# A change to a kernel

A Trainium2 kernel in raw Bass. Each change is traced through the code before it is run; then its result is given, and at the end why.

## The inputs

From the reference program:

~~~python
D_MODEL = 1024
BATCH = 1
SEQ = 1024
DEPTH = 1
DEC_BATCH = 1
DEC_SEQ = 64
PAST_LEN = 1024
CHUNK = 64
NORM_EPS = 1e-6
LOG_FLOOR = 1e-30
HG_HEADS = 4
HG_DK = 128
HG_DV = 128
HG_KW = HG_HEADS * HG_DK
HG_W = HG_HEADS * HG_DV
GLA_HEADS = 4
GLA_DK = 64
GLA_DV = 128
GLA_KW = GLA_HEADS * GLA_DK
GLA_W = GLA_HEADS * GLA_DV
GLA_GATE_RANK = 16
GLA_GATE_NORM = 16.0
IN_SPLITS = (HG_KW, HG_KW, HG_W, HG_W, GLA_KW, GLA_KW, GLA_W, GLA_W, GLA_GATE_RANK, D_MODEL, D_MODEL)
IN_COLS = sum(IN_SPLITS)
N_GROUPS = 4
EXPERTS_PER_GROUP = 8
N_EXPERTS = N_GROUPS * EXPERTS_PER_GROUP
TOPK_IN_GROUP = 2
D_EXPERT = 512
MOE_BLOCK = 128
kernel_name = 'hybrid_hgrn2_gla_hmoe_stream_step'
_drawn_inputs = setup_inputs
def setup_inputs(seed: int = 0) -> dict:
    key = jax.random.key(seed)
    ks = jax.random.split(key, 32)
    f32 = jnp.float32
    def nrm(k, shape, scale):
        return jax.random.normal(k, shape, f32) * scale
    D = D_MODEL
    return {
        'x_prompt': nrm(ks[0], (BATCH, SEQ, D), 1.0),
        'x_sample': nrm(ks[1], (DEC_BATCH, DEC_SEQ, D), 1.0),
        'c_prompt': nrm(ks[2], (BATCH, D), 1.0),
        'c_sample': nrm(ks[3], (DEC_BATCH, D), 1.0),
        'state_hgrn': nrm(ks[4], (DEPTH, DEC_BATCH, HG_HEADS, HG_DK, HG_DV), 0.5),
        'state_gla': nrm(ks[5], (DEPTH, DEC_BATCH, GLA_HEADS, GLA_DK, GLA_DV), 2.0),
        'w_ada': nrm(ks[6], (DEPTH, D, 6 * D), 0.5 * D ** -0.5),
        'b_ada': nrm(ks[7], (DEPTH, 6 * D), 0.02),
        'norm_mix': 1.0 + nrm(ks[8], (DEPTH, D), 0.02),
        'norm_ffn': 1.0 + nrm(ks[9], (DEPTH, D), 0.02),
        'w_in': nrm(ks[10], (DEPTH, D, IN_COLS), D ** -0.5),
        'hg_lb': nrm(ks[11], (DEPTH, HG_KW), 0.5),
        'hg_onorm': 1.0 + nrm(ks[12], (DEPTH, HG_DV), 0.02),
        'w_gk2': nrm(ks[13], (DEPTH, GLA_GATE_RANK, GLA_KW), GLA_GATE_RANK ** -0.5),
        'b_gk': nrm(ks[14], (DEPTH, GLA_KW), 0.1),
        'gla_onorm': 1.0 + nrm(ks[15], (DEPTH, GLA_DV), 0.02),
        'w_br_a': nrm(ks[16], (DEPTH, HG_W, D), HG_W ** -0.5),
        'w_br_b': nrm(ks[17], (DEPTH, GLA_W, D), GLA_W ** -0.5),
        'w_out': nrm(ks[18], (DEPTH, D, D), D ** -0.5),
        'w_rg': nrm(ks[19], (DEPTH, D, N_GROUPS), D ** -0.5),
        'b_rg': nrm(ks[20], (DEPTH, N_GROUPS), 0.01),
        'w_re': nrm(ks[21], (DEPTH, D, N_EXPERTS), D ** -0.5),
        'b_re': nrm(ks[22], (DEPTH, N_EXPERTS), 0.01),
        'w_e_gate': nrm(ks[23], (DEPTH, N_EXPERTS, D, D_EXPERT), D ** -0.5),
        'w_e_up': nrm(ks[24], (DEPTH, N_EXPERTS, D, D_EXPERT), D ** -0.5),
        'w_e_down': nrm(ks[25], (DEPTH, N_EXPERTS, D_EXPERT, D), D_EXPERT ** -0.5),
        'norm_final': 1.0 + nrm(ks[26], (D,), 0.02),
    }
def setup_inputs(seed=0):
    import zlib
    import numpy as np
    out = dict(_drawn_inputs(seed))
    spreads = {}
    factors = {'state_hgrn': 8.0,
     'norm_ffn': 5.388,
     'hg_onorm': 8.0,
     'gla_onorm': 8.0,
     'b_rg': 8.0,
     'b_re': 8.0,
     'norm_final': 2.776}
    for name, (base, spread) in spreads.items():
        noise = np.random.default_rng([zlib.crc32(name.encode()), seed]).standard_normal(out[name].shape)
        drawn = base * np.exp(spread * noise) if base else spread * noise
        out[name] = __import__('jax').numpy.asarray(drawn.astype(out[name].dtype))
    for name, factor in factors.items():
        out[name] = (out[name] * factor).astype(out[name].dtype)
    return out
~~~

## The kernel

This version passes the check below. Parts that the changes do not touch are left out, as marked.

~~~python
from contextlib import ExitStack
import numpy as np
import concourse.bass as bass
from concourse import mybir
F32 = mybir.dt.float32
F32R = mybir.dt.float32r
BF16 = mybir.dt.bfloat16
I32 = mybir.dt.int32
U32 = mybir.dt.uint32
ALU = mybir.AluOpType
ACT = mybir.ActivationFunctionType
AX = mybir.AxisListType
P = 128
D = 1024
# ... lines 15 to 17 left out
T = T_PROMPT + T_SAMPLE
NT = T_PROMPT // P
TILES = [(i * P, P) for i in range(NT)] + [(T_PROMPT, T_SAMPLE)]
COLS = [(0, 364), (364, 364), (728, 360)]
# ... lines 22 to 29 left out
HALVES = (64, 32, 16, 8, 4, 2, 1)
NL = len(HALVES)
START = 20
def after(n):
    return n + START
# ... lines 35 to 74 left out
def condition(nc, a, mod_d, h_hi, h_lo, ident):
# ... lines 76 to 78 left out
    with Stage(nc, "c") as s:
# ... lines 80 to 87 left out
        scale = s.sb("scale", [P, KD, 2])
# ... lines 89 to 119 left out
        def _(sp):
# ... lines 121 to 124 left out
            for j in range(NA):
# ... lines 126 to 128 left out
                for t in {1: (0,), 2: (1,), 3: (2,)}.get(j, (j - 1,) if 4 <= j <= NT + 1 else ()):
                    src, n = rows_of(t)
# ... lines 131 to 151 left out
        def _(act):
            nc.scalar.preload_act_table_set("natural_log_exp_and_others")
            bias = a["b_ada"].rearrange("l (j r c) -> l j r c", r=4, c=P)
            for r in range(4):
                for g in range(2):
                    act.dma_start(b_ada[32 * r + g:32 * r + g + 1], bias[:, :, r, :]).then_inc(bias_in, 16)
            act.wait_ge(small_in, landed(3))
            nc.scalar.activation(c_tmp[:, :], c_rows[:, :], ACT.Abs).then_inc(c_act, 1)
            act.wait_ge(c_act, after(1))
            nc.scalar.activation(c_tmp[:, :], c_tmp[:, :], ACT.Exp, scale=-1.0).then_inc(c_act, 1)
            act.wait_ge(c_act, after(2))
            nc.scalar.activation(c_tmp[:, :], c_tmp[:, :], ACT.Ln, bias=1.0).then_inc(c_act, 1)
            act.wait_ge(c_dve, after(1))
            nc.scalar.activation(c_sig[:, :], c_sig[:, :], ACT.Exp).then_inc(c_act, 1)
            act.wait_ge(eps_ready, after(1))
            def normalise(t):
                src, n = rows_of(t)
# ... lines 169 to 174 left out
                nc.scalar.activation(junk[0:n, :], x[0:n, t % 4, :], ACT.Square, scale=float(D) ** -0.5,
                                     accum_out=q[:, 0:1]).then_inc(sumsq, 1)
                act.wait_ge(sumsq, after(t + 1))
                nc.scalar.activation(q[:, 1:2], q[:, 0:1], ACT.Ln, bias=eps[0:n, :]).then_inc(rstd_act, 1)
                act.wait_ge(rstd_act, after(2 * t + 1))
                nc.scalar.activation(q[:, 2:3], q[:, 1:2], ACT.Exp, scale=-0.5).then_inc(rstd_act, 1)
            def modulate(t):
# ... lines 182 to 187 left out
                for k in range(KD):
                    m = nc.scalar.activation(hf[:, t % 2, k, 0:n], p_x[:, t % 2, k, 0:n], ACT.Identity,
                                             scale=scale[:, k, g:g + 1], bias=shift[:, k, g:g + 1])
# ... lines 191 to 199 left out
        def _(dve):
            dve.wait_ge(c_act, after(3))
            nc.vector.scalar_tensor_tensor(out=c_sig[:, :], in0=c_rows[:, :], scalar=0.0, in1=c_tmp[:, :],
                                           op0=ALU.min, op1=ALU.subtract).then_inc(c_dve, 1)
# ... lines 204 to 228 left out
            def low_half(t):
                t0, n = TILES[t]
                dve.wait_ge(hi_done, after(t + 1))
                nc.vector.tensor_tensor(h_lo[:, :, t0:t0 + n], hf[:, t % 2, :, 0:n],
                                        h_hi[:, :, t0:t0 + n].bitcast(F32), ALU.subtract).then_inc(lo_done, 1)
# ... lines 234 to 240 left out
            nc.vector.scalar_tensor_tensor(out=scale[:, :, :], in0=turned[:, KD:2 * KD, :], scalar=1.0,
# ... lines 242 to 285 left out
def mixers(nc, a, h_hi, h_lo, ident, mix_d, gate_d, outs, consts):
    UNITS = [("gla", 0), ("gla", 1), ("hg", 0), ("hg", 1), ("hg", 2), ("hg", 3)]
    NU, NC = len(UNITS), len(COLS)
    SUB = [2 if kind == "gla" else 1 for kind, _ in UNITS]
    NS = [(NT + 1) * n for n in SUB]
    HG = [kind == "hg" for kind, _ in UNITS]
    NX = [4 if kind == "gla" else 2 for kind, _ in UNITS]
    AX_ = [2 if kind == "gla" else 1 for kind, _ in UNITS]
    def total(per, u):
        return sum(per[:u])
    N_HG = [total([int(x) for x in HG], u) for u in range(NU + 1)]
    J0, X0, H0, G0 = ([total(per, u) for u in range(NU + 1)] for per in (NS, [NT * n for n in SUB], SUB, NX))
    N_GLA = [u - N_HG[u] for u in range(NU + 1)]
    def column(u, name):
        kind, i = UNITS[u]
        if kind == "hg":
            return {"z": Z_HG, "q": Q_HG, "v0": V_HG, "g0": G_HG, "x0": GATE_A + i * P, "x1": GATE_A + i * P + P}[name] + i * P
# ... lines 303 to 305 left out
    def first(u):
        return ["z"] if HG[u] else ["logit", "k"]
    def middle(u):
        return ["q"] + [f"x{n}" for n in range(AX_[u])] + [f"v{n}" for n in range(SUB[u])] + [f"g{n}" for n in range(SUB[u])]
    def filling(u):
        nxt = [(u + 1, name) for name in first(u + 1)] if u + 1 < NU else []
        return nxt + [(u, f"x{n}") for n in range(AX_[u], NX[u])]
    order = [(0, name) for name in first(0)]
    for u_ in range(NU):
        order += [(u_, name) for name in middle(u_)] + filling(u_)
    loads = [b for b in order if b[1] != "logit"]
    group = {b: i * NC for i, b in enumerate(order)}
# ... lines 318 to 324 stand in the diff
        w_hi, w_lo = s.sb("w_hi", [P, 2, KD, P], F32R), s.sb("w_lo", [P, 2, KD, P], F32R)
        k = [s.sb(f"k{i}", [P, T]) for i in range(2)]
        q, b, t1, tg = s.sb("q", [P, T]), s.sb("b", [P, T]), s.sb("t1", [P, T]), s.sb("tg", [P, T])
        x = [s.sb(f"x{i}", [P, T]) for i in range(2)]
        v, g = [s.sb(f"v{i}", [P, T]) for i in range(2)], [s.sb(f"g{i}", [P, T]) for i in range(2)]
        lev = s.sb("lev", [P, NL, T])
# ... lines 331 to 333 left out
        diag, sc = s.sb("diag", [P, 2, NL, 64]), s.sb("sc", [P, 2, P])
# ... lines 335 to 343 left out
        proj_done, proj_kept = s.sem("proj_done"), s.sem("proj_kept")
        z_act, z_dve, k_exp, b_done = s.sem("z_act"), s.sem("z_dve"), s.sem("k_exp"), s.sem("b_done")
# ... lines 346 to 348 left out
        g_act, g_dve, x_act, x_dve = s.sem("g_act"), s.sem("g_dve"), s.sem("x_act"), s.sem("x_dve")
# ... lines 350 to 355 left out
        o_scaled, o_ready, o_out = s.sem("o_scaled"), s.sem("o_ready"), [s.sem(f"o_out{i}") for i in range(2)]
# ... lines 357 to 359 left out
        def kept(u, name):
            return after(group[u, name] + NC)
        def out_landed(u, sub):
            return landed(sum(1 for n in SUB[:u] if n > sub))
# ... lines 364 to 375 left out
        def _(pool):
# ... lines 377 to 379 left out
            nc.gpsimd.tensor_tensor(lr_lo[:, :, :], lr_w[:, :, :], lr_hi[:, :, :].bitcast(F32), ALU.subtract).then_inc(lr_split, 1)
            for n in range(len(loads)):
                pool.wait_ge(w_in[n % 2], landed(n // 2 + 1))
                if n >= 2:
                    pool.wait_ge(proj_done, after(group[loads[n - 2]] + NC))
                nc.gpsimd.tensor_copy(w_hi[:, n % 2], w[:, n % 2]).then_inc(w_hi_done, 1)
                pool.wait_ge(w_hi_done, after(n + 1))
                nc.gpsimd.tensor_tensor(w_lo[:, n % 2], w[:, n % 2], w_hi[:, n % 2].bitcast(F32), ALU.subtract).then_inc(w_lo_done, 1)
        @block.tensor
        def _(pe):
            def project(u, name, c):
                c0, n = COLS[c]
                e = group[u, name] + c
                pe.wait_ge(proj_kept, after(e - 1))
                if name == "logit":
# ... lines 395 to 405 left out
            def turn(u, i):
# ... lines 407 to 409 left out
                for sub in range(SUB[u]):
                    m = nc.tensor.transpose(p_tok[0:n, (1 + sub) * P:(2 + sub) * P], v[sub][:, t0:t0 + n], ident[:, :])
                m.then_inc(tok_turned, 1)
            def scores(u, j):
                i, sub = divmod(j, SUB[u])
                t0, n = TILES[i]
                ch = slice(sub * (P // SUB[u]), (sub + 1) * (P // SUB[u]))
                pe.wait_ge(sc_masked, after(J0[u] + j - 1))
                pe.wait_ge(cross_ready, after(X0[u] + min(j, NT * SUB[u]) - 1))
                for l in range(NL):
# ... lines 420 to 424 left out
                if n == P:
                    m = nc.tensor.matmul(p_sc[0:64, j % 2, NL * 64:NL * 64 + 64], lev[ch, 0, t0:t0 + 64],
                                         lev[ch, 0, t0 + 64:t0 + P], start=True, stop=True)
                m.then_inc(sc_done, 1)
            def outputs(u, j):
                i, sub = divmod(j, SUB[u])
                t0, n = TILES[i]
                ch = slice(sub * (P // SUB[u]), (sub + 1) * (P // SUB[u]))
# ... lines 433 to 443 left out
                pe.wait_ge(cross_ready, after(X0[u] + min(j + 1, NT * SUB[u])))
# ... lines 445 to 447 left out
            def mean_square(u, sub, c):
                c0, n = COLS[c]
                pe.wait_ge(o_sq, after(H0[u] + sub + 1))
                pe.wait_ge(rstd_ln, after((H0[u] + sub) * NC + c))
                nc.tensor.matmul(p_tok[:, 0:n], mean[:, :], t1[:, c0:c0 + n], start=True, stop=True).then_inc(ms_done, 1)
# ... lines 453 to 459 left out
                m.then_inc(lr_done, 1)
            pe.wait_ge(lr_kept, after(NC))
            for name in first(0):
                for c in range(NC):
                    project(0, name, c)
            for u in range(NU):
# ... lines 466 to 477 stand in the diff
                pe.wait_ge(rstd_ln, after(H0[u] * NC))
                turn(u, 0)
                scores(u, 0)
                for j in range(NS[u]):
                    if j + 1 < NS[u]:
                        if (j + 1) % SUB[u] == 0:
                            turn(u, (j + 1) // SUB[u])
                        scores(u, j + 1)
                    for (of, name), c in filled(u, j):
                        project(of, name, c)
                    outputs(u, j)
            for c in range(NC):
                mean_square(NU - 1, 0, c)
        @block.scalar
        def _(act):
            nc.scalar.preload_act_table_set("natural_log_exp_and_others")
            def keep(u, name, c):
                c0, n = COLS[c]
                e = group[u, name] + c
                if name[0] == "x" and c == 0:
                    xi = G0[u] + int(name[1])
                    act.wait_ge(gate_out[xi % 2], landed(xi // 2))
                if name[0] == "v" and c == 0:
                    act.wait_ge(o_out[int(name[1])], out_landed(u, int(name[1])))
                if name[0] == "g" and c == 0:
                    act.wait_ge(o_ready, after(H0[u]))
                act.wait_ge(proj_done, after(e + 1))
                dst = {"z": k[u % 2], "k": k[u % 2], "q": q, "logit": b, "v0": v[0], "v1": v[1], "g0": g[0], "g1": g[1]}.get(name)
                if dst is None:
                    dst = x[xi_of(u, name) % 2]
                if name == "logit":
                    i = UNITS[u][1]
                    nc.scalar.activation(dst[:, c0:c0 + n], p_proj[:, e % 2, 0:n], ACT.Identity, bias=b_gk[:, i:i + 1]).then_inc(proj_kept, 1)
                elif name == "q" and not HG[u]:
                    nc.scalar.activation(dst[:, c0:c0 + n], p_proj[:, e % 2, 0:n], ACT.Copy, scale=float(GLA_DK) ** -0.5).then_inc(proj_kept, 1)
                else:
# ... lines 514 to 530 stand in the diff
            def query(u):
                act.wait_ge(proj_kept, kept(u, "q"))
                log_one_plus(q, qe, q_act, 4 * N_HG[u])
            def query_exp(u):
                act.wait_ge(q_dve, after(2 * N_HG[u] + 1))
                nc.scalar.activation(qe[:, :], qe[:, :], ACT.Exp).then_inc(q_act, 1)
            def level(u, l):
                end = T_PROMPT if HALVES[l] == 64 else T
                act.wait_ge(lev_diff, after(2 * (u * NL + l) + 2))
                nc.scalar.activation(lev[:, l, 0:end], lev[:, l, 0:end], ACT.Exp).then_inc(lev_exp, 1)
            def ends(u):
                act.wait_ge(ke_diff, after(2 * u + 2))
                nc.scalar.activation(ke[:, :], ke[:, :], ACT.Exp).then_inc(ke_exp, 1)
                if HG[u]:
                    act.wait_ge(q_dve, after(2 * N_HG[u] + 2))
                nc.scalar.activation(qe[:, :], b[:, :], ACT.Exp).then_inc(eb_done, 1)
                nc.scalar.activation(eb_last[:, u % 2, 0:NT], b[:, P - 1:T_PROMPT:P], ACT.Exp).then_inc(eb_done, 1)
                nc.scalar.activation(eb_last[:, u % 2, NT:NT + 1], b[:, T - 1:T], ACT.Exp).then_inc(eb_done, 1)
# ... lines 549 to 559 stand in the diff
                act.wait_ge(x_dve, after(xi + 1))
                nc.scalar.activation(x[xi % 2][:, :], x[xi % 2][:, :], ACT.Exp).then_inc(x_act, 1)
                act.wait_ge(x_act, after(4 * xi + 4))
                act.dma_start(gate_d[2 * i + n_ if HG[u] else KD + 4 * i + n_], x[xi % 2][:, :]).then_inc(gate_out[xi % 2], 16)
            def gate_g(u, sub):
                temp_free(u, AX_[u], sub)
                act.wait_ge(proj_kept, kept(u, f"g{sub}"))
                log_one_plus(g[sub], tg, g_act, 4 * (H0[u] + sub))
            def gate_g_exp(u, sub):
                act.wait_ge(g_dve, after(2 * (H0[u] + sub) + 1))
                nc.scalar.activation(tg[:, :], tg[:, :], ACT.Exp).then_inc(g_act, 1)
            def keep_output(u, j):
                i, sub = divmod(j, SUB[u])
# ... lines 573 to 575 left out
            def keep_tok(u, i):
                t0, n = TILES[i]
                act.wait_ge(tok_turned, after(u * (NT + 1) + i + 1))
                act.wait_ge(u_done, after(J0[u] + (i - 1) * SUB[u]))
                nc.scalar.activation(tok[0:n, i % 2, 0:1 + SUB[u], :], p_tok[0:n, 0:(1 + SUB[u]) * P].rearrange("p (a c) -> p a c", c=P),
                                     ACT.Copy).then_inc(tok_kept, 1)
            def square(u, sub):
                act.wait_ge(o_kept, after(J0[u + 1]))
                act.wait_ge(b_done, after((NT + 1) * min(u + 2, NU)))
                act.wait_ge(o_scaled, after(H0[u] + sub))
                nc.scalar.activation(t1[:, :], v[sub][:, :], ACT.Square).then_inc(o_sq, 1)
            def rstd_part(u, sub, c):
                c0, n = COLS[c]
                act.wait_ge(ms_done, after((H0[u] + sub) * NC + c + 1))
                nc.scalar.activation(t1[:, c0:c0 + n], p_tok[:, 0:n], ACT.Ln, bias=eps[:, :]).then_inc(rstd_ln, 1)
            def rstd(u, sub):
                act.wait_ge(rstd_ln, after((H0[u] + sub + 1) * NC))
                nc.scalar.activation(t1[:, :], t1[:, :], ACT.Exp, scale=-0.5).then_inc(rstd_done, 1)
            def output_out(u, sub):
                kind, i = UNITS[u]
                act.wait_ge(o_ready, after(H0[u] + sub + 1))
                act.dma_start(mix_d[i if HG[u] else HG_HEADS + 2 * i + sub], v[sub][:, :]).then_inc(o_out[sub], 16)
            def states_out(u):
                kind, i = UNITS[u]
                prompt, sample = outs[kind]
                for dst, slot, last in ((prompt, 0, NT), (sample, 3, NT + 1)):
                    act.wait_ge(state_ready, after(u * (NT + 1) + last))
                    act.dma_start(dst[i * P:(i + 1) * P, :], state[:, slot, :]).then_inc(state_out, 16)
            for c, (c0, n) in enumerate(COLS):
                act.wait_ge(lr_done, after(c + 1))
                nc.scalar.activation(lr[:, c0:c0 + n], p_tok[0:RANK, 0:n], ACT.Copy).then_inc(lr_kept, 1)
            act.wait_ge(lr_in, landed(3))
            for name in first(0):
# ... lines 609 to 670 stand in the diff
                        gate_x_out(u, 1)
                    if name == "g0":
                        gate_g(u, 0)
                    if name == "g1":
                        gate_g(u, 1)
                act.wait_ge(state_ready, after(u * (NT + 1)))
                act.dma_start(state[:, 2, :], starts[kind][i * P:(i + 1) * P, :]).then_inc(state_in, 16)
                for j in range(NS[u]):
                    if j % SUB[u] == 0:
                        keep_tok(u, j // SUB[u])
                    if j:
                        keep_output(u, j - 1)
                    if j == 0:
# ... lines 684 to 707 stand in the diff
            for sub in range(2):
                act.wait_ge(o_out[sub], out_landed(NU, sub))
                act.wait_ge(gate_out[sub], landed(G0[NU] // 2))
# ... lines 711 to 730 stand in the diff
            def halves(ap, h):
                end = T_PROMPT if h == 64 else T
                return ap[:, 0:end].rearrange("p (n c h) -> p n c h", c=2, h=h), end // (2 * h)
            def level_diff(u, l):
                h = HALVES[l]
                bb, m = halves(b, h)
                ll, _ = halves(lev[:, l], h)
                r = bb[:, :, 0, h - 1:h].broadcast_to([P, m, h])
                V.tensor_tensor(ll[:, :, 0, :], r, bb[:, :, 0, :], ALU.subtract).then_inc(lev_diff, 1)
                V.tensor_tensor(ll[:, :, 1, :], bb[:, :, 1, :], r, ALU.subtract).then_inc(lev_diff, 1)
            def ends_diff(u):
                for c0, n, m in ((0, P, NT), (T_PROMPT, T_SAMPLE, 1)):
                    bb = b[:, c0:c0 + n * m].rearrange("p (m n) -> p m n", n=n)
                    V.tensor_tensor(ke[:, c0:c0 + n * m].rearrange("p (m n) -> p m n", n=n),
                                    bb[:, :, n - 1:n].broadcast_to([P, m, n]), bb, ALU.subtract).then_inc(ke_diff, 1)
            def query_low(u):
                dve.wait_ge(q_act, after(4 * N_HG[u] + 3))
                V.scalar_tensor_tensor(out=qe[:, :], in0=q[:, :], scalar=0.0, in1=qe[:, :],
                                       op0=ALU.min, op1=ALU.subtract).then_inc(q_dve, 1)
            def query_scale(u):
                dve.wait_ge(q_act, after(4 * N_HG[u] + 4))
                V.scalar_tensor_tensor(out=q[:, :], in0=q[:, :], scalar=float(HG_DK) ** -0.5, in1=qe[:, :],
                                       op0=ALU.mult, op1=ALU.mult).then_inc(q_dve, 1)
                dve.wait_ge(q_dve, after(2 * N_HG[u] + 2))
            def level_keys(u, l):
                ll, _ = halves(lev[:, l], HALVES[l])
                kk, _ = halves(k[u % 2], HALVES[l])
                dve.wait_ge(lev_exp, after(u * NL + l + 1))
                V.tensor_tensor(ll[:, :, 0, :], ll[:, :, 0, :], kk[:, :, 0, :], ALU.mult).then_inc(lev_half, 1)
            def level_queries(u, l):
                ll, _ = halves(lev[:, l], HALVES[l])
                qq, _ = halves(q, HALVES[l])
                V.tensor_tensor(ll[:, :, 1, :], ll[:, :, 1, :], qq[:, :, 1, :], ALU.mult).then_inc(lev_ready, 1)
            def ends(u):
                dve.wait_ge(ke_exp, after(u + 1))
                V.tensor_tensor(ke[:, :], ke[:, :], k[u % 2][:, :], ALU.mult).then_inc(ends_ready, 1)
                dve.wait_ge(eb_done, after(3 * u + 3))
                V.tensor_tensor(qe[:, :], qe[:, :], q[:, :], ALU.mult).then_inc(ends_ready, 1)
            def gate_x(u, n_):
                xi = G0[u] + n_
                dve.wait_ge(x_act, after(4 * xi + 3))
                V.scalar_tensor_tensor(out=x[xi % 2][:, :], in0=x[xi % 2][:, :], scalar=0.0, in1=tg[:, :],
                                       op0=ALU.min, op1=ALU.subtract).then_inc(x_dve, 1)
            def gate_g(u, sub):
                dve.wait_ge(g_act, after(4 * (H0[u] + sub) + 3))
                V.scalar_tensor_tensor(out=tg[:, :], in0=g[sub][:, :], scalar=0.0, in1=tg[:, :],
                                       op0=ALU.min, op1=ALU.subtract).then_inc(g_dve, 1)
            def gate_g_scale(u, sub):
                dve.wait_ge(g_act, after(4 * (H0[u] + sub) + 4))
                V.tensor_tensor(g[sub][:, :], g[sub][:, :], tg[:, :], ALU.mult).then_inc(g_dve, 1)
            def output(u, sub):
                onorm = consts["onorm_hg" if HG[u] else "onorm_gla"]
                dve.wait_ge(rstd_done, after(H0[u] + sub + 1))
                V.tensor_tensor(v[sub][:, :], v[sub][:, :], t1[:, :], ALU.mult).then_inc(o_scaled, 1)
                dve.wait_ge(o_scaled, after(H0[u] + sub + 1))
                dve.wait_ge(g_dve, after(2 * (H0[u] + sub) + 2))
                V.scalar_tensor_tensor(out=v[sub][:, :], in0=v[sub][:, :], scalar=onorm[:, 0:1], in1=g[sub][:, :],
                                       op0=ALU.mult, op1=ALU.mult).then_inc(o_ready, 1)
            def mask(u, j):
                i, sub = divmod(j, SUB[u])
                n = TILES[i][1]
                dve.wait_ge(sc_done, after(J0[u] + j + 1))
                V.tensor_tensor(diag[0:n, j % 2], p_sc[0:n, j % 2, 0:NL * 64].rearrange("p (l t) -> p l t", t=64),
# ... lines 794 to 796 left out
                if n == P:
                    V.tensor_copy(sc[0:64, j % 2, 64:P], p_sc[0:64, j % 2, NL * 64:NL * 64 + 64]).then_inc(cross_ready, 1)
# ... lines 799 to 802 left out
            def advance(u, j):
                i, sub = divmod(j, SUB[u])
                if sub != SUB[u] - 1:
                    return
                of, to = (i % 2, (i + 1) % 2) if i < NT else (2, 3)
                dve.wait_ge(u_done, after(J0[u] + j + 1))
                dve.wait_ge(state_ready, after(u * (NT + 1) + i))
                if i == NT:
                    dve.wait_ge(state_in, landed(u + 1))
                V.scalar_tensor_tensor(out=state[:, to, :], in0=state[:, of, :], scalar=eb_last[:, u % 2, i:i + 1],
# ... lines 813 to 819 stand in the diff
                dve.wait_ge(sc_done, after(J0[u]))
                dve.wait_ge(u_done, after(J0[u]))
                for l in range(NL):
                    level_diff(u, l)
                    if l == 3:
                        ends_diff(u)
                if HG[u]:
# ... lines 827 to 850 stand in the diff
                    gate_g_scale(u, 0)
                dve.wait_ge(state_out, landed(2 * u))
                V.memset(state[:, 0, :], 0.0).then_inc(state_zero, 1)
                gate_g(u, SUB[u] - 1)
                mask(u, 0)
                gate_g_scale(u, SUB[u] - 1)
                for j in range(NS[u]):
# ... lines 858 to 872 stand in the diff
    with Stage(nc, "m") as s:
        mix = s.sb("mix", [P, 3, T])
        mix_hi, mix_lo = s.sb("mix_hi", [P, 2 * K, T], F32R), s.sb("mix_lo", [P, 2 * K, T], F32R)
        w = s.sb("w", [P, 2, 2 * K, P])
        w_hi, w_lo = s.sb("w_hi", [P, 2, 2 * K, P], F32R), s.sb("w_lo", [P, 2, 2 * K, P], F32R)
        gate = s.sb("gate", [P, 2, 2, T])
        merged = s.sb("merged", [P, 2, T])
        part = s.sb("part", [P, 2, 512])
# ... lines 881 to 892 left out
        def _(sp):
            raise_to_start(sp, s)
            with sp.Fori(0, KD // 2) as i:
                for j in range(2):
# ... lines 897 to 902 left out
                    sp.wait_ge(b_gated, after((2 * i + j - 1) * NC))
# ... lines 904 to 908 left out
        def _(pool):
            with pool.Fori(0, KD // 2) as i:
                for j in range(2):
                    pool.wait_ge(w_in[j], landed(2 * i + 2))
                    pool.wait_ge(b_done, after((2 * i + j - 1) * NC))
# ... lines 914 to 917 left out
                    nc.gpsimd.tensor_tensor(w_lo[:, j], w[:, j], w_hi[:, j].bitcast(F32), ALU.subtract).then_inc(w_lo_done, 1)
        @block.scalar
        def _(act):
# ... lines 921 to 928 left out
            with act.Fori(0, KD // 2) as i:
                for j in range(2):
                    act.wait_ge(piece_done, after((2 * i + j + 1) * NC))
# ... lines 932 to 934 left out
        def _(dve):
            V = nc.vector
            for u in range(2 * K):
                dve.wait_ge(mix_hi_done, after(u + 1))
                V.tensor_tensor(mix_lo[:, u, :], mix[:, u % 3, :], mix_hi[:, u, :].bitcast(F32), ALU.subtract).then_inc(mix_lo_done, 1)
            with dve.Fori(0, KD // 2) as i:
                for j in range(2):
                    n0 = (2 * i + j) * NC
                    dve.wait_ge(gate_in[j], landed(2 * i + 2))
                    for c, (c0, n) in enumerate(COLS):
                        r = part[:, c % 2, 0:n]
                        dve.wait_ge(a_done, after(n0 + c + 1))
                        V.tensor_tensor(merged[:, j, c0:c0 + n], gate[:, j, 0, c0:c0 + n], p_a[:, c % 2, 0:n], ALU.mult).then_inc(a_gated, 1)
                        dve.wait_ge(b_done, after(n0 + c + 1))
                        V.tensor_tensor(r, gate[:, j, 1, c0:c0 + n], p_b[:, c % 2, 0:n], ALU.mult).then_inc(b_gated, 1)
                        dve.wait_ge(b_gated, after(n0 + c + 1))
                        V.tensor_tensor(merged[:, j, c0:c0 + n], merged[:, j, c0:c0 + n], r, ALU.add).then_inc(piece_done, 1)
                    dve.wait_ge(m_hi_done, after(2 * i + j + 1))
                    V.tensor_tensor(m_lo[:, bass.ds(i * 2 + j, 1), :].rearrange("p a t -> p (a t)"), merged[:, j, :],
                                    m_hi[:, bass.ds(i * 2 + j, 1), :].rearrange("p a t -> p (a t)").bitcast(F32),
                                    ALU.subtract).then_inc(m_lo_done, 1)
        @block.tensor
        def _(pe):
            with pe.Fori(0, KD // 2) as i:
                for j in range(2):
                    n0 = (2 * i + j) * NC
                    pe.wait_ge(w_lo_done, after(2 * i + j + 1))
                    for c, (c0, n) in enumerate(COLS):
                        pe.wait_ge(b_gated, after(n0 + max(c - 1, 0)))
# ... lines 964 to 970 left out
def rstd_newton(V, eng, q, done, n0):
    V.tensor_scalar(q[:, 3:4], q[:, 0:1], EPS, q[:, 2:3], ALU.add, ALU.mult).then_inc(done, 1)
    eng.wait_ge(done, after(n0 + 1))
    V.tensor_scalar(q[:, 4:5], q[:, 3:4], q[:, 2:3], -0.5, ALU.mult, ALU.mult).then_inc(done, 1)
    eng.wait_ge(done, after(n0 + 2))
    V.tensor_scalar(q[:, 5:6], q[:, 4:5], 1.5, q[:, 2:3], ALU.add, ALU.mult).then_inc(done, 1)
    eng.wait_ge(done, after(n0 + 3))
def out_router(nc, a, mod_d, x2_d, h2_d, m_hi, m_lo, ident, consts, route):
    NTT = NT + 1
    eid, pos, wts, m_all = route["eid"], route["pos"], route["wts"], route["m_all"]
    with Stage(nc, "o") as s:
# ... lines 982 to 984 left out
        x, x2, h2 = s.sb("x", [P, 2, D]), s.sb("x2", [P, 2, D]), s.sb("h2", [P, 2, D])
# ... lines 986 to 1014 left out
        def _(sp):
# ... lines 1016 to 1020 left out
            for g in range(2):
                for i, part in enumerate((2, 4, 3)):
                    sp.dma_start(rows[:, g, i, :], mod_d[g:g + 1, part * D:(part + 1) * D].partition_broadcast(P)).then_inc(rows_in, 16)
            sp.dma_start(x2[:, 0, :], a["norm_ffn"].partition_broadcast(P)).then_inc(rows_in, 16)
# ... lines 1025 to 1028 left out
            def store(t):
                t0, n = TILES[t]
                sp.wait_ge(x2_ready, after(t + 1))
                sp.dma_start(x2_d[t0:t0 + n, :], x2[0:n, t % 2, :]).then_inc(x2_out[t % 2], 16)
                sp.wait_ge(h2_ready, after(t + 1))
                sp.dma_start(h2_d[t0:t0 + n, :], h2[0:n, t % 2, :]).then_inc(h2_out[t % 2], 16)
            for t in range(NTT):
                src, n = x_rows(t)
                if t >= 2:
                    sp.wait_ge(x2_ready, after(t - 1))
                sp.dma_start(x[0:n, t % 2, :], src).then_inc(x_in[t % 2], 16)
# ... lines 1040 to 1220 left out
NE = 32
F = 512
CAP = 128
RING = 4
# ... lines 1225 to 1239 left out
def dispatch(nc, a, consts, route, table_d, early):
    NTT = NT + 1
    NK = 2 * NTT
    eid, pos = (route[x][:, :, :].rearrange("p t k -> p (t k)") for x in ("eid", "pos"))
    with Stage(nc, "d") as s:
# ... lines 1245 to 1249 left out
        first, base, slot, over = (s.sb(x, [P, NK]) for x in ("first", "base", "slot", "over"))
        dest = s.sb("dest", [P, NK], I32)
        before, owner = s.sb("before", [1, NOVER, NE]), s.sb("owner", [1, NOVER])
        p_c = s.psum("c", [P, 512])
        filled, counted, placed, slots_ready, emptied, tabled = (
            s.sem("filled"), s.sem("counted"), s.sem("placed"), s.sem("slots_ready"), s.sem("emptied"), s.soft_sem("tabled"))
# ... lines 1256 to 1326 left out
def experts(nc, a, table_d, h2_d, y_d, ident, early):
    N, KF, HALF = CAP, F // P, 512
    order = weight_order()
    place = {m: i for i, m in enumerate(order)}
    with Stage(nc, "e") as s:
# ... lines 1332 to 1335 left out
        tbl, src = s.sb("tbl", [N, NE], I32), s.sb("src", [N, NE], I32)
# ... lines 1337 to 1354 left out
        def _(sp):
# ... lines 1356 to 1359 left out
            for i, (part, e) in enumerate(order):
                if i >= RING:
                    was, of = order[i - RING]
# ... lines 1363 to 1512 left out
def overflow(nc, a, route, table_d, h2_d, y_d, ident):
    N, FIRST, COUNT, KF = P, NE * CAP, NOVER, F // P
    with Stage(nc, "v") as s:
# ... lines 1516 to 1520 left out
        tbl, src = s.sb("tbl", [N, COUNT], I32), s.sb("src", [N, COUNT], I32)
# ... lines 1522 to 1644 left out
def combine(nc, a, mod_d, x2_d, y_d, outs, consts, route):
    NTT = NT + 1
    wts = route["wts"]
    with Stage(nc, "z") as s:
        g2, nf = s.sb("g2", [P, 2, D]), s.sb("nf", [P, D])
        y, x2 = s.sb("y", [P, 4, 2, D]), s.sb("x2", [P, 4, D])
        y1, x3, out, junk = s.sb("y1", [P, 3, D]), s.sb("x3", [P, 2, D]), s.sb("out", [P, 2, D]), s.sb("junk", [P, D])
# ... lines 1652 to 1661 left out
        def _(sp):
# ... lines 1663 to 1674 left out
            for t in range(NTT):
                t0, n = TILES[t]
                dst = outs[0][0, t0:t0 + n, :] if t < NT else outs[1][0]
# ... lines 1678 to 1751 left out
def program(nc, a, outs, scratch):
    with Stage(nc, "all") as s:
# ... lines 1754 to 1765 left out
        filled, consts_in = s.sem("filled"), s.sem("consts_in")
# ... lines 1767 to 1802 left out
def kernel(**inputs):
# ... lines 1804 to 1811 left out
    outs = [nc.dram_tensor(f"out_{i}", shape, F32, kind="ExternalOutput").ap() for i, shape in enumerate(OUTPUTS)]
# ... lines 1813 to 1816 left out
~~~

## The check

Each version is built for the chip and then run in the instruction-level simulator with its race detector on. The run must end, and the outputs must be finite and agree with the reference within bounds. A version can fail by a data race, a semaphore race, a deadlock, NaN or inf, wrong values, a read of memory that it has not written, or a refusal by the build. The simulator fills memory that was never written with NaN and refuses most reads of bytes that still belong to an earlier tile.

## Change 1, to the kernel above

~~~diff
--- before.py
+++ after.py
@@ -318,7 +318,10 @@
     load_no = {b: i for i, b in enumerate(loads)}
     def filled(u, j):
         groups = [(b, c) for b in filling(u) for c in range(NC)]
-        return groups[len(groups) * j // NS[u]:len(groups) * (j + 1) // NS[u]]
+        return groups[-(-len(groups) * j // NS[u]):-(-len(groups) * (j + 1) // NS[u])]
+    def filled_by(u, name):
+        of = u if name[0] == "x" else u + 1
+        return next(j for j in range(NS[u]) if ((of, name), NC - 1) in filled(u, j))
     ones, masks, eps, mean = consts["ones"], consts["masks"], consts["eps"], consts["mean"]
     with Stage(nc, "x") as s:
         w = s.sb("w", [P, 2, KD, P])
@@ -466,12 +469,12 @@
                 for n_, name in enumerate(middle(u)):
                     for c in range(NC):
                         project(u, name, c)
-                        if u and n_ == 0:
-                            mean_square(u - 1, 0, c)
-                        if u and n_ == 1 and c > 0 and SUB[u - 1] == 2:
-                            mean_square(u - 1, 1, c - 1)
-                        if u and n_ == 2 and c == 0 and SUB[u - 1] == 2:
-                            mean_square(u - 1, 1, 2)
+                        if u and n_ == 0 and c > 0:
+                            mean_square(u - 1, 0, c - 1)
+                        if u and n_ == 1 and c == 0:
+                            mean_square(u - 1, 0, 2)
+                        if u and n_ == 2 and SUB[u - 1] == 2:
+                            mean_square(u - 1, 1, c)
                 pe.wait_ge(lev_ready, after((u + 1) * NL))
                 pe.wait_ge(ends_ready, after(2 * u + 2))
                 pe.wait_ge(proj_kept, kept(u, f"v{SUB[u] - 1}"))
@@ -514,17 +517,24 @@
                     nc.scalar.activation(dst[:, c0:c0 + n], p_proj[:, e % 2, 0:n], ACT.Copy).then_inc(proj_kept, 1)
             def xi_of(u, name):
                 return G0[u] + int(name[1])
+            def log_one_plus_part(part, src, dst, sem, n0):
+                if part == 0:
+                    nc.scalar.activation(dst[:, :], src[:, :], ACT.Abs).then_inc(sem, 1)
+                if part == 1:
+                    act.wait_ge(sem, after(n0 + 1))
+                    nc.scalar.activation(dst[:, :], dst[:, :], ACT.Exp, scale=-1.0).then_inc(sem, 1)
+                if part == 2:
+                    act.wait_ge(sem, after(n0 + 2))
+                    nc.scalar.activation(dst[:, :], dst[:, :], ACT.Ln, bias=1.0).then_inc(sem, 1)
             def log_one_plus(src, dst, sem, n0):
-                nc.scalar.activation(dst[:, :], src[:, :], ACT.Abs).then_inc(sem, 1)
-                act.wait_ge(sem, after(n0 + 1))
-                nc.scalar.activation(dst[:, :], dst[:, :], ACT.Exp, scale=-1.0).then_inc(sem, 1)
-                act.wait_ge(sem, after(n0 + 2))
-                nc.scalar.activation(dst[:, :], dst[:, :], ACT.Ln, bias=1.0).then_inc(sem, 1)
-            def decay(u):
+                for part in range(3):
+                    log_one_plus_part(part, src, dst, sem, n0)
+            def decay_part(u, part):
                 name = first(u)[0]
-                act.wait_ge(proj_kept, kept(u, name))
-                act.wait_ge(o_scaled, after(H0[u - 1] if u else 0))
-                log_one_plus(k[u % 2] if HG[u] else b, t1, z_act, 3 * u)
+                if part == 0:
+                    act.wait_ge(proj_kept, kept(u, name))
+                    act.wait_ge(o_scaled, after(H0[u - 1] if u else 0))
+                log_one_plus_part(part, k[u % 2] if HG[u] else b, t1, z_act, 3 * u)
             def decay_key(u):
                 act.wait_ge(z_dve, after(3 * u + 2))
                 nc.scalar.activation(k[u % 2][:, :], k[u % 2][:, :], ACT.Exp).then_inc(k_exp, 1)
@@ -549,11 +559,15 @@
             def temp_free(u, xs, gs):
                 act.wait_ge(x_dve, after(G0[u] + xs))
                 act.wait_ge(g_dve, after(2 * (H0[u] + gs)))
+            def gate_x_part(u, n_, part):
+                xi = G0[u] + n_
+                if part == 0:
+                    temp_free(u, n_, 0 if n_ < AX_[u] else SUB[u])
+                    act.wait_ge(proj_kept, kept(u, f"x{n_}"))
+                log_one_plus_part(part, x[xi % 2], tg, x_act, 4 * xi)
             def gate_x(u, n_):
-                xi = G0[u] + n_
-                temp_free(u, n_, 0 if n_ < AX_[u] else SUB[u])
-                act.wait_ge(proj_kept, kept(u, f"x{n_}"))
-                log_one_plus(x[xi % 2], tg, x_act, 4 * xi)
+                for part in range(3):
+                    gate_x_part(u, n_, part)
             def gate_x_out(u, n_):
                 xi = G0[u] + n_
                 kind, i = UNITS[u]
@@ -609,62 +623,73 @@
                 for c in range(NC):
                     keep(0, name, c)
                 if name == first(0)[0]:
-                    decay(0)
+                    for part in range(3):
+                        decay_part(0, part)
             for u in range(NU):
                 kind, i = UNITS[u]
                 two = bool(u) and SUB[u - 1] == 2
+                if HG[u]:
+                    decay_key(u)
                 if u:
                     square(u - 1, 0)
                 keep(u, "q", 0)
                 level(u, 0)
                 level(u, 1)
                 if u:
-                    rstd_part(u - 1, 0, 0)
+                    gate_x_part(u - 1, NX[u - 1] - 1, 0)
                 keep(u, "q", 1)
                 level(u, 2)
+                if u:
+                    rstd_part(u - 1, 0, 0)
                 level(u, 3)
+                keep(u, "q", 2)
+                if HG[u]:
+                    query(u)
                 if u:
                     rstd_part(u - 1, 0, 1)
-                keep(u, "q", 2)
+                    gate_x_part(u - 1, NX[u - 1] - 1, 1)
+                keep(u, "x0", 0)
+                level(u, 4)
                 if u:
                     rstd_part(u - 1, 0, 2)
                     rstd(u - 1, 0)
-                    states_out(u - 1)
-                level(u, 4)
-                if two:
-                    square(u - 1, 1)
-                keep(u, "x0", 0)
-                if HG[u]:
-                    query(u)
-                level(u, 5)
-                keep(u, "x0", 1)
-                if two:
-                    rstd_part(u - 1, 1, 0)
-                level(u, 6)
                 if HG[u]:
                     query_exp(u)
+                keep(u, "x0", 1)
+                if u:
+                    states_out(u - 1)
+                level(u, 5)
+                if u:
+                    gate_x_part(u - 1, NX[u - 1] - 1, 2)
+                level(u, 6)
                 if u:
                     output_out(u - 1, 0)
                 keep(u, "x0", 2)
                 if two:
-                    rstd_part(u - 1, 1, 1)
+                    square(u - 1, 1)
+                if u:
+                    gate_x_out(u - 1, NX[u - 1] - 1)
                 gate_x(u, 0)
                 rest = middle(u)[2:]
                 for n_, name in enumerate(rest):
                     keep(u, name, 0)
                     if n_ == 0:
+                        ends(u)
                         if two:
-                            rstd_part(u - 1, 1, 2)
-                            rstd(u - 1, 1)
-                        ends(u)
+                            rstd_part(u - 1, 1, 0)
                     keep(u, name, 1)
                     if n_ == 0:
                         gate_x_out(u, 0)
                         if two:
-                            output_out(u - 1, 1)
+                            rstd_part(u - 1, 1, 1)
+                    if n_ == 1 and two:
+                        output_out(u - 1, 1)
                     if name == "g1":
                         gate_g_exp(u, 0)
                     keep(u, name, 2)
+                    if n_ == 0 and two:
+                        rstd_part(u - 1, 1, 2)
+                        rstd(u - 1, 1)
                     if name == "x1":
                         gate_x(u, 1)
                     if name == "v0" and not HG[u]:
@@ -684,24 +709,21 @@
                         gate_g_exp(u, SUB[u] - 1)
                     for (of, name), c in filled(u, j):
                         keep(of, name, c)
-                        if c == NC - 1:
-                            if name in ("z", "logit"):
-                                decay(of)
-                            elif name[0] == "x":
-                                gate_x(of, int(name[1]))
-                        if c == 1 and name == "x1" and HG[u] and u + 1 < NU and HG[u + 1]:
-                            decay_key(u + 1)
-                        if c == 1 and name == "x3":
-                            if HG[u + 1]:
-                                decay_key(u + 1)
+                    if u + 1 < NU and 0 <= j - filled_by(u, first(u + 1)[0]) < 3:
+                        decay_part(u + 1, j - filled_by(u, first(u + 1)[0]))
+                    if not HG[u]:
+                        if 0 <= j - filled_by(u, "x2") < 3:
+                            gate_x_part(u, 2, j - filled_by(u, "x2"))
+                        if j == filled_by(u, "x2") + 4:
                             gate_x_out(u, 2)
                 keep_output(u, NS[u] - 1)
-                gate_x_out(u, NX[u] - 1)
             u = NU - 1
             square(u, 0)
+            gate_x(u, NX[u] - 1)
             for c in range(NC):
                 rstd_part(u, 0, c)
             rstd(u, 0)
+            gate_x_out(u, NX[u] - 1)
             states_out(u)
             output_out(u, 0)
             act.wait_ge(state_out, landed(2 * NU))
@@ -711,20 +733,19 @@
         @block.vector
         def _(dve):
             V = nc.vector
-            def decay(u):
+            def decay_log(u):
+                dve.wait_ge(z_act, after(3 * u + 3))
+                V.scalar_tensor_tensor(out=t1[:, :], in0=(k[u % 2] if HG[u] else b)[:, :], scalar=0.0, in1=t1[:, :],
+                                       op0=ALU.min, op1=ALU.subtract).then_inc(z_dve, 1)
+            def decay_bound(u):
                 kk = k[u % 2]
-                dve.wait_ge(z_act, after(3 * u + 3))
+                dve.wait_ge(z_dve, after(3 * u + 1))
                 if HG[u]:
-                    V.scalar_tensor_tensor(out=t1[:, :], in0=kk[:, :], scalar=0.0, in1=t1[:, :],
-                                           op0=ALU.min, op1=ALU.subtract).then_inc(z_dve, 1)
-                    dve.wait_ge(z_dve, after(3 * u + 1))
                     V.tensor_tensor(kk[:, :], t1[:, :], kk[:, :], ALU.subtract).then_inc(z_dve, 1)
                     V.tensor_scalar(t1[:, :], t1[:, :], LOG_FLOOR, None, ALU.max).then_inc(z_dve, 1)
                 else:
-                    V.scalar_tensor_tensor(out=t1[:, :], in0=b[:, :], scalar=0.0, in1=t1[:, :],
-                                           op0=ALU.min, op1=ALU.subtract).then_inc(z_dve, 1)
-                    dve.wait_ge(z_dve, after(3 * u + 1))
                     V.tensor_scalar(t1[:, :], t1[:, :], 1.0 / 16.0, None, ALU.mult).then_inc(z_dve, 2)
+            def decay_sum(u):
                 dve.wait_ge(z_dve, after(3 * u + 3))
                 for t0, n in TILES:
                     V.tensor_tensor_scan(b[:, t0:t0 + n], ones[:, 0:n], t1[:, t0:t0 + n], 0.0, ALU.mult, ALU.add).then_inc(b_done, 1)
@@ -813,7 +834,9 @@
                                        in1=p_u[:, 0:DV], op0=ALU.mult, op1=ALU.add).then_inc(state_ready, 1)
             V.memset(sc[:, :, :], 0.0).then_inc(sc_zero, 1)
             dve.wait_ge(sc_zero, after(1))
-            decay(0)
+            decay_log(0)
+            decay_bound(0)
+            decay_sum(0)
             for u in range(NU):
                 two = bool(u) and SUB[u - 1] == 2
                 dve.wait_ge(b_done, after((NT + 1) * (u + 1)))
@@ -827,24 +850,27 @@
                     dve.wait_ge(k_exp, after(N_HG[u] + 1))
                 else:
                     dve.wait_ge(proj_kept, kept(u, "k"))
-                for l in range(4):
+                for l in range(NL):
                     level_keys(u, l)
+                if HG[u]:
+                    query_low(u)
+                    query_scale(u)
+                else:
+                    dve.wait_ge(proj_kept, kept(u, "q"))
+                level_queries(u, 0)
+                level_queries(u, 1)
                 if u:
                     output(u - 1, 0)
-                if HG[u]:
-                    query_low(u)
-                else:
-                    dve.wait_ge(proj_kept, kept(u, "q"))
+                level_queries(u, 2)
+                level_queries(u, 3)
+                if u:
+                    gate_x(u - 1, NX[u - 1] - 1)
                 for l in range(4, NL):
-                    level_keys(u, l)
-                if HG[u]:
-                    query_scale(u)
+                    level_queries(u, l)
                 gate_x(u, 0)
-                for l in range(NL):
-                    level_queries(u, l)
+                ends(u)
                 if two:
                     output(u - 1, 1)
-                ends(u)
                 if not HG[u]:
                     gate_x(u, 1)
                     gate_g(u, 0)
@@ -858,15 +884,16 @@
                     if j + 1 < NS[u]:
                         mask(u, j + 1)
                     advance(u, j)
-                    for (of, name), c in filled(u, j - 1) if j else []:
-                        if c == NC - 1:
-                            if name in ("z", "logit"):
-                                decay(of)
-                            elif name[0] == "x":
-                                gate_x(of, int(name[1]))
-                for (of, name), c in filled(u, NS[u] - 1):
-                    if c == NC - 1 and name[0] == "x":
-                        gate_x(of, int(name[1]))
+                    if u + 1 < NU:
+                        if j == filled_by(u, first(u + 1)[0]) + 3:
+                            decay_log(u + 1)
+                        if j == filled_by(u, first(u + 1)[0]) + 4:
+                            decay_bound(u + 1)
+                    if not HG[u] and j == filled_by(u, "x2") + 3:
+                        gate_x(u, 2)
+                if u + 1 < NU:
+                    decay_sum(u + 1)
+            gate_x(NU - 1, NX[NU - 1] - 1)
             output(NU - 1, 0)
 def merge(nc, a, mix_d, gate_d, m_hi, m_lo):
     NC, K = len(COLS), 4
~~~

### Trace

1. Hunks, in order.
   - `filled` takes ceilings instead of floors, and `filled_by` is new.
   - PE: the `mean_square` calls move among the projections (PSUM `p_tok`, semaphores `o_sq`, `rstd_ln`, `ms_done`).
   - ACT: `log_one_plus` and `decay` are split into parts (`t1`, `z_act`).
   - ACT: `gate_x_part` is new (`tg`, `x`, `x_act`).
   - ACT unit body: reordered. `decay_key`, `query`, `query_exp`, the `level` calls, `rstd_part`, `square`, and the previous unit's last x gate (now handled in the next unit) all move.
   - ACT j loop: parts are placed by `filled_by`; the tail gains `gate_x` and `gate_x_out`.
   - DVE: `decay` becomes `decay_log`, `decay_bound` and `decay_sum`.
   - DVE unit body: all seven `level_keys` now precede `query_low` and `query_scale`, and `output`, `gate_x` and `ends` move.
   - DVE j loop: `decay_log`, `decay_bound` and `gate_x(u, 2)` are placed by `filled_by`, and `decay_sum` follows the loop.

2. Ceiling slices. With NT = 8 and NC = 3, NS = [18, 18, 9, 9, 9, 9].
   - Unit 0 has 12 pieces over 18 trips. `-(-12*j//18)` gives starts 0, 1, 2, 2, 3 for j = 0..4, so logit's last piece (index 2) falls at j = 3. k's (5) falls at j = 7, x2's (8) at j = 12 and x3's (11) at j = 16. At j = 17 the slice is [12:12].
   - Unit 1 has 9 pieces: z ends at j = 4, x2 at j = 10, x3 at j = 16.
   - Unit 2 has 6 pieces over 9 trips: z ends at j = 3 and x1 at j = 7.
   - Each piece is used once, and PE and ACT read the same function, so projection order and keep order agree.

3. Do the delayed parts fit inside the loops? In unit 0, decay parts run at j = 3, 4, 5, `decay_log` at 6 and `decay_bound` at 7. The x2 parts run at 12, 13, 14, DVE `gate_x` at 15 and `gate_x_out` at 16, below 18. Unit 1: z 4, 5, 6 then 7, 8; x2 10..12, 13, 14. Unit 2: 3, 4, 5 then 6, 7, below 9. All are reached.

4. `t1` between units. `decay_part(u, 0)` still waits `o_scaled, after(H0[u - 1] if u else 0)`, so both outputs of the unit before last have read `t1`. `square` waits `b_done, after((NT + 1) * min(u + 2, NU))`, which `decay_sum(u + 1)` supplies at the end of DVE unit u. DVE reaches that before it enters the next unit, so no cycle arises there.

5. `tg` and `x` for the postponed gate. `gate_x_part(u - 1, last, 0)` calls `temp_free`, which waits for the earlier x gates and for `g_dve` at 2*H0[u]. For u = 1 that means xi = 3, `x_dve` at 3 and `g_dve` at 4, all issued during unit 0. The postponed gate lies in `x[1]`, while `keep(u, "x0", 0)` writes `x[0]`, since G0 is [0, 4, 8, 10, 12, 14]. `gate_x(u, 0)` then waits `x_dve` at G0[u], which follows DVE `gate_x(u - 1, last)`. `gate_x_out` of the old gate precedes it on ACT, so the fours of `x_act` stay in sequence.

6. PE and ACT in unit 1, `mean_square(0, 0, c)`. PE issues q0, q1, ms0, q2, ms1, x0_0, ms2. ACT does `square`, keep q0, keep q1, `rstd_part` 0, keep q2, `rstd_part` 1, keep x0_0, `rstd_part` 2. From ACT, `project` needs only `proj_kept, after(e - 1)`, one piece behind. This chain moves. For sub 1, ms0 comes after x1_0, `square(0, 1)` after keep x0_2, and its wait `o_scaled` at 1 is met by DVE `output(0, 0)`.

7. DVE against ACT in unit 1 (GLA). DVE's `for l in range(NL): level_keys(u, l)` needs all seven `lev_exp`. ACT reaches `level(1, 6)` with no wait on anything DVE does after the keys: `query` and `query_exp` are guarded by `HG[u]`, and `states_out(0)` waits `state_ready` from unit 0. `output_out(0, 0)`, which needs `o_ready`, comes after `level(u, 6)`. Unit 1 passes this point.

8. The same question in unit 2, the first HG unit, where N_HG[2] = 0. Which comes first on ACT, `query_exp` or the later levels? The new order is:
   - `level(u, 4)`
   - `rstd_part(u - 1, 0, 2)`, `rstd(u - 1, 0)`
   - `if HG[u]: query_exp(u)`
   - `keep(u, "x0", 1)`, `states_out(u - 1)`
   - `level(u, 5)`, the gate part, `level(u, 6)`

   `query_exp(2)` waits `q_dve, after(2 * N_HG[u] + 1)`, which is 21 with START = 20. The printed increments of `q_dve` are in `query_low` and `query_scale` on DVE. GLA units call neither, so `q_dve` still stands at 20.

9. What does DVE need before `query_low(2)`? It runs `level_keys(2, l)` for l = 0..6 first. Each has `dve.wait_ge(lev_exp, after(u * NL + l + 1))`. For l = 4 the value is 14 + 5 + 20 = 39, met by ACT's `level(2, 4)`. For l = 5 it is 40. `lev_exp` is incremented only in `level`, once per call: 14 from units 0 and 1, then l = 0..4 of unit 2 give 39. The 40th needs `level(2, 5)`, which ACT issues after `query_exp(2)`.

10. Can queue depth dissolve the cycle? The Trainium skill's PSUM page calls the ScalarE and VectorE queues strict FIFO, and its TensorE page says only PE reorders, pulling LDWEIGHTS ahead. `act.wait_ge` of 21 holds everything behind it on ACT, and `dve.wait_ge` of 40 holds `query_low` on DVE. ACT waits for DVE's `query_low`; DVE waits for ACT's `level(2, 5)`. The cycle is closed on every schedule. In the old order DVE issued `query_low` after four keys, and ACT issued `query_exp` after `level(u, 6)`, so neither half of the cycle existed.

11. Does ACT actually arrive there? `query(2)` waits only for q kept and for its own `q_act` increments. `rstd_part(1, 0, 2)` needs ms2, which PE issues after x0_0, kept by ACT before `level(u, 4)`. `decay_key(2)` needs `z_dve` at 8 increments, given by `decay_bound(2)` at j = 8 of unit 1. DVE's key loop needs `k_exp` from `decay_key(2)`, which comes first on ACT. Both engines reach their waits.

12. Remaining places. The tail's `gate_x(u, NX[u] - 1)` and DVE `gate_x(NU - 1, ...)` pair up, and `rstd` and `output` follow, with no cycle. `decay_bound` adds 2 for both kinds, so `z_dve` reaches 3u + 3. In units 0 and 1 no unordered access appeared in the printed lines; the left-out lines of `outputs` and `keep_output` cannot be judged.

13. Weighing: the one fault found is the circular wait in unit 2 between `query_exp(2)` (`q_dve` 21) and `level_keys(2, 5)` (`lev_exp` 40). It does not depend on timing, and nothing earlier in units 0 and 1 was seen to fail. The forecast is a deadlock.

Verdict before the run: it deadlocks (chance of passing: 2 in 100).

### Result

The version deadlocked.

~~~text
DeadlockException: Deadlock detected!
simulate(): machine quiescent with 16 timeline(s) still parked — deadlock:
  core 0 I-1200: parked on SemWait { wait: SyncWait { sync_type: semaphore, id: 109, ant_name: Some("x_w_lo_done"), wait_mode: sem_ge_imm, wait_value: Some(46), wait_reg: None }, receive_overhead_ns: 0 }
  core 0 I-1364: parked on SemWait { wait: SyncWait { sync_type: semaphore, id: 110, ant_name: Some("x_proj_done"), wait_mode: sem_ge_imm, wait_value: Some(98), wait_reg: None }, receive_overhead_ns: 35 }
  core 0 I-4239: parked on SemWait { wait: SyncWait { sync_type: semaphore, id: 111, ant_name: Some("x_proj_kept"), wait_mode: sem_ge_imm, wait_value: Some(94), wait_reg: None }, receive_overhead_ns: 12 }
  core 0 I-7434: parked on SemWait { wait: SyncWait { sync_type: semaphore, id: 117, ant_name: Some("x_q_dve"), wait_mode: sem_ge_imm, wait_value: Some(21), wait_reg: None }, receive_overhead_ns: 8 }
  core 0 I-8642: parked on SemWait { wait: SyncWait { sync_type: semaphore, id: 119, ant_name: Some("x_lev_exp"), wait_mode: sem_ge_imm, wait_value: Some(40), wait_reg: None }, receive_overhead_ns: 7 }
[cut]
~~~

## Trying a fix

Steps 8 to 10 found this fault. I-7434 is `query_exp(2)` on ACT, parked on `x_q_dve` 21; I-8642 is `level_keys(2, 5)` on DVE, parked on `x_lev_exp` 40. The other printed parks wait behind them, and the list is cut. ACT must issue `level(u, 6)` before `query_exp(u)`.

~~~diff
--- before.py
+++ after.py
@@ -654,6 +654,4 @@
                     rstd_part(u - 1, 0, 2)
                     rstd(u - 1, 0)
-                if HG[u]:
-                    query_exp(u)
                 keep(u, "x0", 1)
                 if u:
@@ -663,4 +661,6 @@
                     gate_x_part(u - 1, NX[u - 1] - 1, 2)
                 level(u, 6)
+                if HG[u]:
+                    query_exp(u)
                 if u:
                     output_out(u - 1, 0)
~~~

All seven `lev_exp` increments now precede the wait for `query_low`, so DVE finishes its keys and supplies `q_dve`. `query_exp` still precedes `output_out(u - 1, 0)`, which needs DVE's `output` behind `query_scale`. No count changes. The remaining risk is a second fault in the HG units, which the first run never got past: the postponed gate, `t1`, or a left-out line. The printed waits there appear ordered and free of cycles, so a pass is likely. Chance of passing: 86 in 100.

The patched version passed the check.

The run confirms that the circular wait is gone and that no second fault stops the check; the patched version was not run on a chip. The patch cures the fault. It gives up the early `query_exp(u)`, which now follows `level(u, 6)`. "ACT must issue `level(u, 6)` before `query_exp(u)`" is too strong: `query_low(u)` moved on DVE ahead of `level_keys(u, 5)` would also break the cycle, though that was not run.

## Why change 1 failed

The deciding rule is program order on each engine: an increment that stands behind a wait cannot help to satisfy that wait. The code gives the order, and the Trainium skill's PSUM page calls the ScalarE and VectorE queues strict FIFO. Before the change, DVE issued `query_low` after four keys and ACT issued `query_exp` after its last level. The waits are part of the program, so a chip would hang too; not run.

The trace in hindsight. Steps 8 to 10 decided it, and they hold. The failing run settles step 11's question whether both engines reach their waits. It stopped in unit 2, so it could not test step 12's remarks on the tail; the patched version ran through the tail and passed. Step 12 names the unprinted lines of `outputs` and `keep_output`, but the verdict does not rest on them.

To carry over. When work is reordered on in-order engines that signal each other, follow each wait that was moved, or whose increment was moved, to the instruction that satisfies it, and list the waits that stand before that instruction on its own engine. Do the same for those waits in turn, for every kind of unit. A wait on another engine closes no cycle by itself; the chain must never need an increment that stands behind the wait it started from.
